# A change to a kernel

A Trainium2 kernel in raw Bass. Each change is traced through the code before it is run; then its result is given, and at the end why.

## The inputs

From the reference program:

~~~python
D_MODEL = 1024
BATCH = 1
SEQ = 512
DEPTH = 1
D_CONV = D_MODEL
CONV_WIDTH = 3
HEAD_DIM = 64
N_HEADS = D_MODEL // HEAD_DIM
N_KV_HEADS = N_HEADS // 8
GROUP = N_HEADS // N_KV_HEADS
WINDOW = 128
BLOCK = 128
N_BUCKETS = 32
MAX_DISTANCE = 128
D_FF = 4 * D_MODEL
EPS = 1e-6
NEG_INF = -1e30
Q_COLS = N_HEADS * HEAD_DIM
KV_COLS = N_KV_HEADS * HEAD_DIM
IN_COLS = 3 * D_CONV + Q_COLS + 2 * KV_COLS + 2 * D_MODEL
SPLITS = (D_CONV, 2 * D_CONV, 3 * D_CONV,
          3 * D_CONV + Q_COLS,
          3 * D_CONV + Q_COLS + KV_COLS,
          3 * D_CONV + Q_COLS + 2 * KV_COLS,
          3 * D_CONV + Q_COLS + 2 * KV_COLS + D_MODEL)
kernel_name = "hybrid_conv_swa_gated_block"
_drawn_inputs = setup_inputs
def setup_inputs(seed: int = 0) -> dict:
    key = jax.random.key(seed)
    ks = jax.random.split(key, 14)
    f32 = jnp.float32
    nrm = lambda k, shape, scale: jax.random.normal(k, shape, f32) * scale
    return {
        "x": nrm(ks[0], (BATCH, SEQ, D_MODEL), 1.0),
        "attn_norm_g": 1.0 + nrm(ks[1], (DEPTH, D_MODEL), 0.05),
        "w_in": nrm(ks[2], (DEPTH, D_MODEL, IN_COLS), D_MODEL ** -0.5),
        "conv_w": nrm(ks[3], (DEPTH, CONV_WIDTH, D_CONV), CONV_WIDTH ** -0.5),
        "w_conv_out": nrm(ks[4], (DEPTH, D_CONV, D_MODEL), D_CONV ** -0.5),
        "attn_sinks": nrm(ks[5], (DEPTH, N_HEADS), 0.5),
        "rel_bias": nrm(ks[6], (N_BUCKETS, N_HEADS), 0.5),
        "w_attn_out": nrm(ks[7], (DEPTH, Q_COLS, D_MODEL), Q_COLS ** -0.5),
        "w_o": nrm(ks[8], (DEPTH, D_MODEL, D_MODEL), D_MODEL ** -0.5),
        "mlp_norm_g": 1.0 + nrm(ks[9], (DEPTH, D_MODEL), 0.05),
        "w_up": nrm(ks[10], (DEPTH, D_MODEL, D_FF), D_MODEL ** -0.5),
        "w_down": nrm(ks[11], (DEPTH, D_FF, D_MODEL), D_FF ** -0.5),
        "final_norm_g": 1.0 + nrm(ks[12], (D_MODEL,), 0.05),
    }
def setup_inputs(seed=0):
    import zlib
    import numpy as np
    out = dict(_drawn_inputs(seed))
    spreads = {}
    factors = {'attn_sinks': 8.0}
    for name, (base, spread) in spreads.items():
        noise = np.random.default_rng([zlib.crc32(name.encode()), seed]).standard_normal(out[name].shape)
        drawn = base * np.exp(spread * noise) if base else spread * noise
        out[name] = __import__('jax').numpy.asarray(drawn.astype(out[name].dtype))
    for name, factor in factors.items():
        out[name] = (out[name] * factor).astype(out[name].dtype)
    return out
~~~

## The kernel

This version passes the check below. Parts that the changes do not touch are left out, as marked.

~~~python
from contextlib import ExitStack
import numpy as np
import concourse.bass as bass
from concourse import mybir
F32 = mybir.dt.float32
F32R = mybir.dt.float32r
ALU = mybir.AluOpType
ACT = mybir.ActivationFunctionType
P = 128
D = 1024
T = 512
KT = D // P
TB = T // P
HEADS, KV, HD = 16, 2, 64
QUADS = 4
WINDOW, BUCKETS, MAX_DIST = 128, 32, 128
FF = 4 * D
EPS, NEG = 1e-6, -1e30
SCALE = HD ** -0.5
COL_B, COL_C, COL_X, COL_Q = 0, D, 2 * D, 3 * D
COL_KV = 4 * D
COL_GC = COL_KV + 2 * KV * HD
COL_GA = COL_GC + D
SC = 256
S_KV = 0
S_MIX = 1
S_OUT = S_MIX + 3 * 4
STAGES = 13
GC, GA, CO, AO, WO = range(5)
M1, N2, M6, M5, M7, M3, N4 = range(7)
# ... lines 31 to 38 stand in the diff
    exact = BUCKETS // 2
    ratio = np.log(np.maximum(n, exact).astype(np.float32) / exact) / np.log(MAX_DIST / exact)
    large = np.minimum(exact + (ratio * (BUCKETS - exact)).astype(np.int32), BUCKETS - 1)
    return np.where(n < exact, n, large)
def weight_slot(s):
    if s == S_KV:
        return 0
    return (1, 0, 2)[(s - S_MIX) % 3]
def raw_slot(c):
    if c < 2 * S_MIX:
        return 2 + c
    return (c - 2 * S_MIX) % 3
def raw_uses(c):
    return sum(raw_slot(x) == raw_slot(c) for x in range(c + 1))
# ... lines 53 to 63 left out
def part_no(s, i):
    return 7 * PARTED.index(s) + i
# ... lines 66 to 77 left out
    before = [m for m in range(n) if slots[m] == slots[n]]
# ... lines 79 to 100 left out
def frees(engine, half, t):
    return sum(FREES[KINDS[x]][half] == engine for x in range(t + 1))
class Pass:
    def __init__(self, reg, first, end):
        self.reg, self.first, self.end = reg, first, end
def at(f, x, step, it):
    if isinstance(it, int):
        return f(x + step * it)
    v = [f(x + step * i) for i in range(it.first, it.end)]
    slope = v[1] - v[0]
    assert all(b - a == slope for a, b in zip(v, v[1:]))
    return it.reg * slope + (v[0] - slope * it.first)
def keys_of(n):
    return ((1,), P) if isinstance(n, int) and n == 0 else ((0, 1), 0)
def index(it):
    return it if isinstance(it, int) else it.reg
def first_of(it):
    return it if isinstance(it, int) else it.first
def build(nc, x, attn_norm_g, w_in, conv_w, w_conv_out, attn_sinks, rel_bias, w_attn_out, w_o,
          mlp_norm_g, w_up, w_down, final_norm_g, out):
    ctx = ExitStack()
    with ctx:
# ... lines 123 to 134 left out
        h = place("h", [P, 2, KT, T], F32R)
        gates = place("gates", [P, 2, KT, T], offset=h_at)
        qa_at = top[0]
        qa = place("qa", [P, KT, T])
        y = place("y", [P, KT, T])
        one_at = top[0]
        bias = place("bias", [P, HEADS, 2 * P])
        qs = place("qs", [P, KT, 2, P], F32R)
        khi = place("khi", [P, KV, T], F32R)
        vnat = place("vnat", [P, TB, KV * HD])
        xn = place("xn", [P, TB, D], offset=one_at)
        mixed = place("mixed", [P, KT, T], offset=one_at)
        hid = place("hid", [P, KT, T], offset=one_at)
        res = place("res", [P, TB, D], offset=one_at + 4 * KT * T)
        top[0] = max(top[0], one_at + 4 * 2 * KT * T)
# ... lines 150 to 155 left out
        slot_at = [two_at + 2 * KT * T * i for i in range(3)] + [one_at + 6 * KT * T, two_at + 6 * KT * T]
        s_hi_tile = [place(f"s_hi_tile{i}", [P, 4, 2 * P], F32R, offset=o) for i, o in enumerate(slot_at)]
        s_lo_tile = [place(f"s_lo_tile{i}", [P, 4, 2 * P], F32R, offset=o + 2 * 4 * 4 * P) for i, o in enumerate(slot_at)]
        top[0] = max(top[0], two_at + 4 * 2 * KT * T)
        top[0] = max(top[0], two_at + 4 * 2 * KT * T)
# ... lines 161 to 170 left out
        gfin = place("gfin", [P, D], offset=ty_at)
# ... lines 172 to 177 left out
        home_raw = [place(f"home_raw{i}", [P, 2048], offset=o) for i, o in enumerate(home_at)]
        home_lo = [place(f"home_lo{i}", [P, 2048], F32R, offset=o) for i, o in enumerate(home_at)]
        high = [place(f"high{i}", [P, 2048], F32R, offset=o) for i, o in enumerate(high_at)]
        h2_at = [h_at, h_at + BUF, qa_at + 2 * BUF, qa_at + 3 * BUF, h_at + 2 * BUF, two[3], h_at + 3 * BUF]
        h2_hi = [place(f"h2_hi{i}", [P, 4, 2 * P], F32R, offset=o) for i, o in enumerate(h2_at)]
        h2_lo = [place(f"h2_lo{i}", [P, 4, 2 * P], F32R, offset=o + BUF // 2) for i, o in enumerate(h2_at)]
        h2_sum = [place(f"h2_sum{i}", [P, 4, 2 * P], offset=o + BUF // 2) for i, o in enumerate(h2_at)]
# ... lines 185 to 187 left out
        hs_hi = [place(f"hs_hi{i}", [P, 4, 2 * P], F32R, offset=o) for i, o in enumerate(hs_at)]
        hs_lo = [place(f"hs_lo{i}", [P, 4, 2 * P], F32R, offset=o + BUF // 2) for i, o in enumerate(hs_at)]
        hs_sum = [place(f"hs_sum{i}", [P, 4, 2 * P], offset=two[2] + BUF // 2 if i == 1 else o + BUF // 2)
                  for i, o in enumerate(hs_at)]
# ... lines 192 to 201 left out
        pcol = place("pcol", [P, 5 * KT])
        rbt = place("rbt", [HEADS, BUCKETS])
        rrow_at = top[0]
        prow = place("prow", [5 * KT, P])
# ... lines 206 to 212 left out
        rms = place("rms", [P, 2, TB])
# ... lines 214 to 216 left out
        rms3 = place("rms3", [P, 3, TB])
# ... lines 218 to 223 left out
        g1, g2 = 0, KT
        bias_rows = nc.dram_tensor("bias_rows", (HEADS, 3 * P), F32)
        h_sums = nc.dram_tensor("h_sums", (4, 2, P, 8 * P), F32)
        pair = [ctx.enter_context(nc.psum_tensor(f"pair{i}", [P, 2, T], F32)) for i in range(4)]
        bank = [pair[i // 2][:, i % 2, :] for i in range(8)]
# ... lines 229 to 233 left out
        B_KV, B_TILE = 2, 2
        Q_REGION = {N2: 0, M5: 2, M3: 2}
        def sem(name):
            return ctx.enter_context(nc.semaphore(name))
        x_in = [sem(f"x_in{b}") for b in range(TB)]
        raw_in = [sem(f"raw_in{i}") for i in range(4)]
        rows_in, table_in, bias_out, bias_in, out_done = (
            sem(n) for n in ("rows_in", "table_in", "bias_out", "bias_in", "out_done"))
        res_in = [sem(f"res_in{i}") for i in range(2)]
        hi_ready, lo_ready = sem("hi_ready"), sem("lo_ready")
        half_ready = [sem(f"half_ready{j}") for j in range(2)]
        free_act = [sem(f"free_act{j}") for j in range(2)]
        free_dve = [sem(f"free_dve{j}") for j in range(2)]
# ... lines 247 to 253 stand in the diff
        q_t1_base, q_t1_in, q_t3_base, q_t3_in, q_t4, q_t2 = (
            sem(n) for n in ("q_t1_base", "q_t1_in", "q_t3_base", "q_t3_in", "q_t4", "q_t2"))
        q_high, q_low, q_prod = sem("q_high"), sem("q_low"), sem("q_prod")
        q_c11, q_c12, q_c22, q_c21 = (sem(n) for n in ("q_c11", "q_c12", "q_c22", "q_c21"))
        q_c11_base, q_c12_base, q_c22_base = (sem(n) for n in ("q_c11_base", "q_c12_base", "q_c22_base"))
        k_hi, vt_done, v_ready, conv1 = sem("k_hi"), sem("vt_done"), sem("v_ready"), sem("conv1")
        qs_hi, qs_ready, vs_hi, vs_ready = sem("qs_hi"), sem("qs_ready"), sem("vs_hi"), sem("vs_ready")
        qk_ready, logits, shift_ready, exp_ready = (sem(n) for n in
                                                    ("qk_ready", "logits", "shift_ready", "exp_ready"))
        tot_ready, rec_ready, p_ready = sem("tot_ready"), sem("rec_ready"), sem("p_ready")
        t_ready, pt_hi, pt_ready, pt_masked, pv_ready, pv_out = (
# ... lines 265 to 287 left out
        gained, gained_late = sem("gained"), sem("gained_late")
        out_early, out_late = [sem(f"out_early{b}") for b in range(TB)], sem("out_late")
# ... lines 290 to 304 left out
        def weights(s, kh, nh):
# ... lines 306 to 308 left out
            elif is_up(s):
                w, row, col = w_up, 0, D * ((s - WO) // 2)
            else:
                w, row, col = w_down, KT * ((s - WO) // 2 - 1), 0
# ... lines 313 to 317 left out
        def corner(i, j):
            return res[:, 2 * i:2 * i + 2, 512 * j:512 * j + 512]
# ... lines 320 to 333 left out
        def sums_before(s):
            return 4 * sum(x != AO for x in PARTED[:PARTED.index(s)]) if s != AO else 0
# ... lines 336 to 361 left out
        def _(sp):
            def load_chunk(c, step, it, src):
                its = [it] if isinstance(it, int) else range(it.first, it.end)
# ... lines 365 to 377 left out
            def load_x(b):
                sp.dma_start(xn[:, b, :], x[b * P:(b + 1) * P, :]).then_inc(x_in[b], 16)
# ... lines 380 to 394 left out
            sp.wait_ge(xt_ready, 8)
# ... lines 396 to 417 left out
            def load_sum(k):
                for part, t in enumerate(gate_part(HS[k])):
                    sp.dma_start(f32(t[:, :, :]), h_sums[k, part, :, :].rearrange("p (k n) -> p k n", k=4)
                                 ).then_inc(hs_in[k], 16)
            def load_residual(i):
                sp.dma_start(res[:, 2 * i:2 * i + 2, :], x[2 * P * (1 - i):2 * P * (2 - i), :].rearrange(
# ... lines 424 to 439 left out
            load_sum(HS.index(M6))
            sp.wait_ge(t_ready, 4 * (TB - 1) + 3)
            load_sum(HS.index(M5))
# ... lines 443 to 446 left out
            load_sum(HS.index(M7))
            sp.wait_ge(pv_out, 4 * TB)
            load_sum(HS.index(M3))
# ... lines 450 to 460 left out
            load_block(WO, 0, 0)
            load_block(WO, 1, 0)
            wait_used(sp, AO, M5)
            load_residual(0)
            wait_used(sp, AO, M3)
            load_block(WO, 1, 1)
            load_residual(1)
            for s in range(WO + 1, STAGES):
                load_blocks(s)
            sp.wait_ge(squared, 4 * 3 + 2)
            sp.dma_start(gfin[:, :], bass.AP(final_norm_g.tensor, 0, [[0, P], [1, D]])).then_inc(gfin_in, 16)
# ... lines 472 to 478 stand in the diff
                else:
                    sp.wait_ge(out_early[b], 1)
                    store(sp, b, early(b))
            sp.wait_ge(out_done, 16 * 2 * TB)
        @block.gpsimd
        def _(pool):
            g = nc.gpsimd
            g.memset(ident[:, :], 0.0).then_inc(ident_step, 1)
            g.memset(eps[:, :], EPS).then_inc(ident_step, 1)
            pool.wait_ge(ident_step, 2)
            g.affine_select(out=ident[:, :], in_=ident[:, :], compare_op=ALU.not_equal, fill=1.0, base=0,
# ... lines 490 to 512 left out
            def store_sum(i):
                pool.wait_ge(hs_ready, H_SUMS[i] + 1)
                k = HS.index(i)
                for part, t in enumerate((hs_hi[k], hs_lo[k])):
# ... lines 517 to 522 left out
            def mask(n, qd):
                for part, done in enumerate((pt_hi, pt_ready)):
# ... lines 525 to 527 left out
            def add_t3(s):
                pool.wait_ge(b12_in, 16 * s) if s else pool.wait_ge(t3_base, 16)
                if s == GA:
                    pool.wait_ge(hs_in[HS.index(M7)], 32)
# ... lines 532 to 558 left out
            def gain(b):
                pool.wait_ge(ss3_ready, b + 1)
                ch = early(b)
                r = res[:, b, 512 * ch:512 * ch + 512]
                g.tensor_tensor(r, r, gfin[:, 512 * ch:512 * ch + 512], ALU.mult).then_inc(gained, 1)
            pool.wait_ge(gfin_in, 16)
            gain(0)
            gain(1)
        N_ZEROED = 1
        @block.tensor
        def _(pe):
            mm = nc.tensor.matmul
            def transposed_strip(s, step, it, t, tstep, rhs, hooks={}):
                first = first_of(it)
                w = wgt[weight_slot(s + step * first)][:, :, :].rearrange("p c (k n) -> p c k n", k=KT)
                quarters = [(j, e) for j in range(2) for e in range(2)]
                for q, (j, e) in enumerate(quarters):
                    if e == 0 and t + tstep * first > 0:
                        who = FREES[KINDS[t - 1 + tstep * first]][j]
# ... lines 578 to 581 left out
                    for k in range(4 * e, 4 * e + 4):
                        half = cols(j * P, P)
                        wh, wl = w[:, 0, k, half], w[:, 1, k, half]
                        mm(bank[j][:, :], wh, rhs[:, 0, k, :], start=(k == 0), stop=False)
                        mm(bank[j][:, :], wh, rhs[:, 1, k, :], start=False, stop=False)
                        last = mm(bank[j][:, :], wl, rhs[:, 0, k, :], start=False, stop=(k == KT - 1))
# ... lines 588 to 591 left out
            def scores(n, qd):
# ... lines 593 to 598 left out
                for i in range(4):
                    head = 4 * qd + i
                    acc = bank[B_SC + i // 2][:, 256 * (i % 2) + lo:256 * (i % 2) + 256]
# ... lines 602 to 606 left out
            def transpose_probs(n, qd):
                wait(pe, p_ready, 4 * n + (qd + 1))
                wait(pe, pt_ready, 4 * n + qd)
                for i in range(4):
                    c = 2 * (i % 2) + i // 2
                    last = nc.tensor.transpose(bank[B_PT][:, c * P:(c + 1) * P], pr[:, qd % 2, i, P:2 * P], ident[:, :])
                last.then_inc(t_ready, 1)
            def values(n, qd):
                wait(pe, pt_ready, 4 * n + (qd + 1))
                if qd == 0:
                    wait(pe, vs_ready, n + 1)
                wait(pe, pv_out, 4 * n + qd)
                kg = qd // 2
                steps = [(kb, part) for kb in reversed(keys_of(n)[0]) for part in range(2)]
                for e, (kb, part) in enumerate(steps):
                    if e == 2:
                        wait(pe, pt_masked, 8 * n + (2 * qd - 6))
                    last = mm(bank[B_PV][:, :], vs[:, kb, kg, :, :].rearrange("p a d -> p (a d)"), pt[:, part, kb, :],
# ... lines 625 to 635 stand in the diff
                        last.then_inc(xt_ready, 1)
            def idle_transposes(n):
                for _ in range(n):
                    nc.tensor.transpose(bank[KT - 2][:, 3 * P:T], ident[:, :], ident[:, :])
            pe.wait_ge(ident_step, 3)
            idle_transposes(25)
            pe.wait_ge(rows_in, 16 * 3)
            nc.tensor.transpose(bank[KT - 1][:, T - 5 * KT:T], prow[:, :], ident[0:5 * KT, 0:5 * KT]).then_inc(par_t, 1)
            x_transposes(0)
            x_transposes(1)
            idle_transposes(2)
            def q_product(i, between={}):
                at_ = Q_ORDER.index(i)
                whi, wlo = (t[:, :].rearrange("p (k n) -> p k n", k=4) for t in (q_hi[at_ % 2], q_lo[i]))
                if i in HS:
                    ahi, alo = hs_hi[HS.index(i)][:, :, :], hs_lo[HS.index(i)][:, :, :]
# ... lines 652 to 654 left out
                for kind in range(3):
# ... lines 656 to 667 left out
                        elif kind == 2:
                            pe.wait_ge(q_low, at_ + 3)
                        if i in HS:
                            if kind == 0:
                                pe.wait_ge(hs_split, H_HIGHS[i] + 1)
                            elif kind == 1:
                                pe.wait_ge(hs_ready, H_SUMS[i] + 1)
                    seen = 0
                    for k, f in order:
                        if i in (M6, M5) and kind == 0 and (k, f) == (2, 0):
                            pe.wait_ge(q_high, {M6: 8, M5: 10}[i])
# ... lines 679 to 685 stand in the diff
                            elif k % 2 == 0:
                                pe.wait_ge(q_low, 2 * at_ + k // 2 + 1)
                        last = mm(acc[:, f, :], w[:, k, f * P:(f + 1) * P], a_[:, k, :],
                                  start=(i in (M1, N2, M5) and kind == 0 and k == 0 and f % 2 == 0),
                                  stop=(kind == 2 and k == 3), skip_group_check=True)
                        if kind == 2 and k == 3 and f % 2 == 1:
                            last.then_inc(q_prod, 1)
                    if kind in between:
                        between[kind]()
            def late_transposes():
                pe.wait_ge(h_ready, 8)
                x_transposes(2)
                x_transposes(3)
            def kv_strip():
                w = wgt[weight_slot(S_KV)][:, :, :].rearrange("p c (k n) -> p c k n", k=KT)
# ... lines 701 to 713 stand in the diff
                        last = mm(acc, wl, h[:, 0, k, :], start=False, stop=end)
                    last.then_inc(half_ready[j], 1)
            q_product(M1)
            q_product(N2, {0: late_transposes})
            kv_strip()
            pe.wait_ge(q_c11_base, 1)
            def value_transposes():
                pe.wait_ge(free_act[0], 1)
                pe.wait_ge(free_dve[1], 1)
                for b in range(TB):
                    last = nc.tensor.transpose(bank[B_VT][:, b * P:(b + 1) * P], ty[:, 1, b * P:(b + 1) * P],
# ... lines 725 to 756 left out
            def residual_transposes(i, j, r):
                for k in range(4):
                    for b in range(2):
                        last = nc.tensor.transpose(four(r)[:, k, b * P:(b + 1) * P],
                                                   res[:, 2 * i + b, 512 * j + k * P:512 * j + (k + 1) * P], ident[:, :])
# ... lines 762 to 772 left out
            def row_transposes():
                pe.wait_ge(rbc_ready, 1)
                pe.wait_ge(h2_raw, 12)
                for b in range(TB):
                    last = nc.tensor.transpose(bank[7][:, b * P:(b + 1) * P], rbc[:, b, :], ident[:, :])
# ... lines 778 to 807 left out
            def product(s, i, fresh, between={}):
# ... lines 809 to 818 left out
                for at_, (b, kind) in enumerate(order):
                    if n == 0 and kind == 0:
                        pe.wait_ge(free_dve[b], frees("D", b, S_OUT - 1))
# ... lines 822 to 825 left out
                    if b == 0:
                        if kind == 0:
# ... lines 828 to 832 left out
                            elif i in HS:
                                pe.wait_ge(hs_in[HS.index(i)], 32)
# ... lines 835 to 943 left out
        def _(act):
# ... lines 945 to 959 left out
            act.dma_start(prow[0:KT, :], attn_norm_g.rearrange("a (k p) -> (a k) p", p=P)).then_inc(rows_in, 16)
            act.dma_start(prow[KT:2 * KT, :], mlp_norm_g.rearrange("a (k p) -> (a k) p", p=P)).then_inc(rows_in, 16)
            act.dma_start(prow[2 * KT:5 * KT, :], conv_w.rearrange("a t (k p) -> (a t k) p", p=P)).then_inc(rows_in, 16)
            act.wait_ge(ident_step, 2)
            a(rms[:, 0, 0:1], eps[:, :], ACT.Sqrt)
            def root(b):
                act.wait_ge(x_in[b], 16)
                n = SQUARED[b]
                a(ta[:, :, :].rearrange("p a n -> p (a n)")[:, 0:n], xn[:, b, 0:n], ACT.Square,
                  accum_out=ssq[:, b:b + 1]).then_inc(sq_done, 1)
                act.wait_ge(sq_done, b + 1)
                if n < D:
                    act.wait_ge(share_done, b + 1)
                a(rms[:, 0, b:b + 1], ssq[:, b:b + 1], ACT.Sqrt, bias=share[:, b:b + 1] if n < D else eps[:, :],
                  scale=1.0 / D).then_inc(root_done, 1)
            def q_high_half(i, e):
                act.wait_ge((q_b11 if i == M1 else q_b21)[e], 16)
                n = 512 if i == M1 else 1024
                for c0 in range(1024 * e, 1024 * e + 1024, n):
                    a(q_hi[Q_ORDER.index(i) % 2][:, cols(c0, n)], q_raw[i][:, cols(c0, n)], ACT.Copy).then_inc(q_high, 1)
            def q_high_t1(e):
                act.wait_ge(q_t1_in, 16)
                act.wait_ge(q_prod, 2 * Q_ORDER.index(N2) + 2)
# ... lines 983 to 985 left out
                act.wait_ge(q_prod, 2)
                for e in range(2):
                    c = cols(1024 * e, 1024)
                    act.wait_ge(q_t2, e + 1)
                    a(q_hi[0][:, c], q_raw[M6][:, c], ACT.Copy).then_inc(q_high, 1)
            def q_high_part(i):
                at_ = Q_ORDER.index(i)
                if i == N4:
                    act.wait_ge(q_t4, 1)
                else:
                    act.wait_ge({M7: q_t3_in, M3: q_b22}[i], 16)
# ... lines 997 to 1014 stand in the diff
            q_high_half(M1, 1)
# ... lines 1016 to 1036 stand in the diff
                a(hs_hi[k][:, :, :], hs_sum[k][:, :, :], ACT.Copy).then_inc(hs_split, 1)
            def q_copy(i, j, of, done, scale=1.0):
                act.wait_ge(q_prod, 2 * Q_ORDER.index(of) + 2)
                if i:
                    act.wait_ge(hs_step, 4)
                a(four_of(qa, i, j), four(Q_REGION.get(of, 3))[:, :, :], ACT.Copy, scale=scale).then_inc(done, 1)
            q_copy(0, 0, M1, q_c11_base)
            sum_high(M7)
            act.wait_ge(half_ready[0], 1)
            a(ty[:, 1, :], bank[B_KV][:, :], ACT.Copy).then_inc(free_act[0], 1)
            sum_high(M6)
            q_high_t2()
# ... lines 1049 to 1054 left out
            for kg in range(KV):
                for up in range(2):
                    a(khi[HD * up:HD * up + HD, kg, :], bank[B_KV + 1][HD * kg:HD * kg + HD, :], ACT.Copy,
# ... lines 1058 to 1067 left out
            def stage_queries(n):
                wait(act, qk_ready, 4 * n)
                act.wait_ge(free_dve[1], frees("D", 1, S_MIX - 1))
                act.wait_ge(free_act[0], frees("A", 0, S_MIX - 1))
                for par in range(2):
                    half = slice(HD * par, HD * par + HD)
                    a(qs[half, :, par, ::-1], qa[half, :, cols(n * P, P)], ACT.Copy).then_inc(qs_hi, 1)
# ... lines 1075 to 1087 left out
            def probs_hi(n, qd):
                wait(act, pv_ready, 4 * n + qd)
                wait(act, t_ready, 4 * n + (qd + 1))
                a(pt[:, 0, 1, :], bank[B_PT][:, :], ACT.Copy).then_inc(pt_hi, 1)
            def lo_share(n, qd):
                wait(act, pv_ready, 4 * n + (qd + 1))
                a(pv_low[:, :], bank[B_PV][HD:2 * HD, :], ACT.Copy).then_inc(low_out, 1)
            def high_part(s, i):
                n, name = unit(s, i), MOVING[i]
                if name in ("T2", "T4"):
                    act.wait_ge(t_sum, 2 * s + ("T2", "T4").index(name) + 1)
# ... lines 1099 to 1108 left out
            def mixer_block(n, it, before):
# ... lines 1110 to 1115 left out
                for j in range(2):
                    act.wait_ge(half_ready[j], at(lambda v: v + 1, S_MIX, 3, it))
                    a(ta[:, j, :], bank[j][:, :], ACT.Copy).then_inc(free_act[j], 1)
# ... lines 1119 to 1165 left out
            def s_high(s, i):
                at_ = part_no(s, i)
                if i in (M1, N2, N4):
                    if s == CO:
                        for j in range(2):
                            act.wait_ge(free_dve[j], frees("D", j, S_OUT - 1))
# ... lines 1172 to 1180 left out
                src, first = four(0) if (s, i) == (WO, N2) else part_source(s, i), 0
                if (s, i) == (WO, N2):
                    first = 2
                    a(s_hi_tile[slot_of(s, i)][:, 0:2, :], src[:, 0:2, :], ACT.Copy).then_inc(o_first, 1)
                a(s_hi_tile[slot_of(s, i)][:, first:4, :], src[:, first:4, :], ACT.Copy).then_inc(s_hi, 1)
# ... lines 1186 to 1194 left out
            def copy_out(s, dst, i, scale=1.0):
                act.wait_ge(prod, 14 * s + 2 * i + 2)
                if s == GC:
                    act.wait_ge(conv1, 6 * TB)
                    for j in range(2):
                        act.wait_ge(free_dve[j], frees("D", j, S_OUT - 1))
# ... lines 1201 to 1298 left out
            def square_part(n, b, ch, ready):
                act.wait_ge(drained, ready)
                wait(act, ss2_ready, n)
                a(ty[:, 0, :], res[:, b, 512 * ch:512 * ch + 512], ACT.Square,
# ... lines 1303 to 1309 left out
            def last_rows(b, ch):
                return pair[region(STAGES - 1, N4)][:, 1, :] if (b, ch) == (3, 0) else res[:, b, 512 * ch:512 * ch + 512]
            def sum_squares(b, ch, part):
                src = last_rows(b, ch) if part else res[:, b, 512 * ch:512 * ch + 512]
# ... lines 1314 to 1320 left out
            a(rms3[:, 1, 0:1], eps[:, :], ACT.Sqrt)
# ... lines 1322 to 1339 left out
            for s in range(WO + 1, STAGES, 2):
                first = s == WO + 1
                high_part(s, N2)
                if first:
# ... lines 1344 to 1347 left out
                if first:
                    h2_high(M6)
                copy_out(s, zc11, M1)
                if first:
# ... lines 1352 to 1355 left out
                if first:
                    act.wait_ge(rr2_step, 1)
                    a(rr2[:, 0, :], ss2[:, 2, :], ACT.Sqrt, bias=eps[:, :], scale=1.0 / D).then_inc(rr2_step, 1)
                if first:
# ... lines 1360 to 1364 left out
                if first:
                    act.wait_ge(rrow_t, 1)
                    a(rrow[:, :], bank[7], ACT.Copy).then_inc(rrow_ready, 1)
# ... lines 1368 to 1399 left out
            a(rms3[:, 0, :], ss3[:, 0, :], ACT.Identity, bias=eps[:, :], scale=1.0 / D).then_inc(root3_part, 1)
            act.wait_ge(root3_part, 1)
            def root_of(b):
                if b < 3:
                    act.wait_ge(drained, drained_before(STAGES - 1) + 6 + b)
                else:
                    wait_used(act, STAGES - 1, N4)
                act.wait_ge(ss3_ready, TB + b)
                sum_squares(b, 1 - early(b), 1)
                act.wait_ge(ss3_ready, TB + b + 1)
                a(rms3[:, 1, b:b + 1], ss3[:, 1, b:b + 1], ACT.Sqrt, bias=rms3[:, 0, b:b + 1],
                  scale=1.0 / D).then_inc(root3_done, 1)
            def scale_early(b):
# ... lines 1413 to 1419 stand in the diff
                  scale=rms3[:, 2, b:b + 1]).then_inc(out_early[b], 1)
            root_of(0)
            root_of(1)
            scale_early(0)
            root_of(2)
            scale_early(1)
            root_of(3)
            scale_early(3)
            act.wait_ge(out_early[3], 1)
            act.dma_start(out[rows_of(3), 512:D], res[:, 3, 512:D]).then_inc(out_done, 16)
        @block.vector
        def _(dve):
# ... lines 1432 to 1435 left out
                    wait(dve, hi_ready, at(lambda w: 2 * w + e + 1, s, step, it))
                    w = wgt[weight_slot(s1)]
                    v.tensor_tensor(w[:, 1, 1024 * e:1024 * e + 1024], raw[raw_slot(2 * s1 + e)][:, :],
                                    f32(w[:, 0, 1024 * e:1024 * e + 1024]), ALU.subtract).then_inc(lo_ready, 1)
            def share_of_squares(b):
                n = D - SQUARED[b]
                dve.wait_ge(x_in[b], 16)
                v.tensor_tensor_reduce(out=ty[:, b, 0:n], in0=xn[:, b, D - n:D], in1=xn[:, b, D - n:D], scale=1.0 / D,
                                       scalar=EPS, op0=ALU.mult, op1=ALU.add, accum_out=share[:, b:b + 1]
                                       ).then_inc(share_done, 1)
            def scale_x(b):
# ... lines 1447 to 1453 stand in the diff
                v.tensor_tensor(q_lo[i][:, c], q_raw[i][:, c], f32(q_hi[at_ % 2][:, c]), ALU.subtract).then_inc(q_low, 1)
            def q_low_part(i):
                at_ = Q_ORDER.index(i)
                dve.wait_ge(q_high, {M6: 8, M5: 10}.get(i, at_ + 7))
                if i == M6:
# ... lines 1459 to 1482 stand in the diff
            scale_x(1)
            dve.wait_ge(par_t, 1)
            v.tensor_copy(pcol[:, :], bank[KT - 1][:, T - 5 * KT:T]).then_inc(par_ready, 1)
            dve.wait_ge(par_ready, 1)
# ... lines 1487 to 1498 stand in the diff
            late_low(0)
            lo_chunks(S_KV, chunks=(0,))
            late_low(1)
            lo_chunks(S_KV, chunks=(1,))
            late_low(2)
            late_low(3)
            def h_part(part, i, j):
                return f32(four_of(h[:, part, :, :], i, j))
# ... lines 1507 to 1513 stand in the diff
            def h_s2():
                step_done(2)
                dve.wait_ge(wide, 8)
                v.scalar_tensor_tensor(out=hs_sum[1][:, :, :], in0=four_of(qa, 1, 1), scalar=-1.0, in1=hs_sum[0][:, :, :],
                                       op0=ALU.mult, op1=ALU.subtract).then_inc(hs_step, 1)
            def h_s1():
                v.tensor_tensor(hs_sum[2][:, :, :], four_of(qa, 1, 0), four_of(qa, 1, 1), ALU.subtract).then_inc(hs_step, 1)
            def h_s4():
                step_done(3)
                v.tensor_tensor(hs_sum[3][:, :, :], h_part(0, 0, 1), hs_sum[1][:, :, :], ALU.add).then_inc(hs_step, 1)
                step_done(5)
                v.tensor_tensor(hs_sum[3][:, :, :], hs_sum[3][:, :, :], h_part(1, 0, 1), ALU.add).then_inc(hs_step, 1)
            def sum_low(i):
                dve.wait_ge(hs_split, H_HIGHS[i] + 1)
                k = HS.index(i)
# ... lines 1529 to 1537 left out
            def q_add(i, j, of, base, done, op):
                dve.wait_ge(base, 1)
                dve.wait_ge(q_prod, 2 * Q_ORDER.index(of) + 2)
# ... lines 1541 to 1559 left out
            for kg in range(KV):
                src = slice(HD * kg, HD * kg + HD)
                dve.wait_ge(k_hi, 2 * kg + 2)
                for up in range(2):
                    i = v.scalar_tensor_tensor(out=klo[HD * up:HD * up + HD, kg, :], in0=bank[B_KV + 1][src, :],
                                               scalar=SCALE, in1=f32(khi[src, kg, :]), op0=ALU.mult,
# ... lines 1566 to 1570 left out
            v.tensor_copy(vnat[:, :, :], bank[B_VT][:, :].rearrange("p (b n) -> p b n", b=TB)).then_inc(v_ready, 1)
            def stage_queries(n):
                for par in range(2):
                    half, other = slice(HD * par, HD * par + HD), slice(HD - HD * par, 2 * HD - HD * par)
                    wait(dve, qs_hi, 2 * n + (par + 1))
                    v.tensor_tensor(qs[other, :, par, ::-1], qa[half, :, cols(n * P, P)], f32(qs[half, :, par, ::-1]),
# ... lines 1577 to 1582 left out
            def add_bias(n, qd):
                wait_apart(dve, qk_ready, 4 * n + (qd + 1))
                _, lo = keys_of(n)
                for i in range(4):
                    head = 4 * qd + i
                    i_ = v.tensor_tensor_reduce(
                        out=pr[:, qd % 2, i, lo:2 * P],
                        in0=bank[B_SC + i // 2][:, 256 * (i % 2) + lo:256 * (i % 2) + 256],
# ... lines 1591 to 1594 left out
                v.tensor_scalar(neg_m[:, qd % 2, :], top_m[:, qd % 2, :], -1.0, None, ALU.mult)
# ... lines 1596 to 1600 left out
            def normalise(n, qd):
# ... lines 1602 to 1607 left out
                for i in range(4):
                    w = pr[:, s, i, P:2 * P]
                    i_ = v.tensor_scalar(w, w, rec[:, s, i:i + 1], None, ALU.mult)
                i_.then_inc(p_ready, 1)
            def probs_lo(n, qd):
                wait(dve, pt_hi, 4 * n + (qd + 1))
                v.tensor_tensor(pt[:, 1, 1, :], bank[B_PT][:, :], f32(pt[:, 0, 1, :]), ALU.subtract).then_inc(pt_ready, 1)
            def attention_out(n, qd):
                wait_apart(dve, low_out, 4 * n + (qd + 1))
                for par in range(2):
                    hi, lo = (t[0:HD, 256 * par:256 * par + 256].rearrange("p (a n) -> p a n", a=2)[:, :, ::-1]
                              for t in (bank[B_PV], pv_low))
                    i = v.tensor_tensor(qa[HD * par:HD * par + HD, 2 * qd:2 * qd + 2, cols(n * P, P)], hi, lo, ALU.add)
                i.then_inc(pv_out, 1)
            def conv(n, it, j):
                dve.wait_ge(half_ready[j], at(lambda w: w + 1, S_MIX + 1, 3, it))
                dve.wait_ge(free_act[j], at(lambda w: frees("A", j, w), S_MIX, 3, it))
                v.tensor_tensor(tz[:, j, 2:T + 2], bank[j][:, :], ta[:, j, :], ALU.mult).then_inc(free_dve[j], 1)
                dve.wait_ge(free_dve[j], at(lambda w: frees("D", j, w), S_MIX + 1, 3, it))
                def tap(i):
                    return pcol[:, cols(n * 2 + (j + (2 + i) * KT), 1)]
                v.tensor_scalar(ty[:, j, :], tz[:, j, 2:T + 2], tap(2), None, ALU.mult).then_inc(conv1, 1)
                for i in (1, 0):
                    dve.wait_ge(conv1, n * 6 + (3 * j + 2 - i))
                    v.scalar_tensor_tensor(out=ty[:, j, :], in0=tz[:, j, i:T + i], scalar=tap(i), in1=ty[:, j, :],
                                           op0=ALU.mult, op1=ALU.add).then_inc(conv1, 1)
            def conv_gate(n, it, j):
                dve.wait_ge(half_ready[j], at(lambda w: w + 1, S_MIX + 2, 3, it))
                wait(dve, conv1, n * 6 + (3 * j + 3))
                v.tensor_tensor(y[:, cols(n * 2 + j, 1), :], bank[j][:, :].rearrange("p (a n) -> p a n", a=1),
                                ty[:, j:j + 1, :], ALU.mult).then_inc(free_dve[j], 1)
# ... lines 1639 to 1667 left out
            def mixer_block(n, it, before):
                first = before is None
                if not first:
# ... lines 1671 to 1674 left out
                if not first:
                    attention_out(before, 2)
                add_bias(n, 0)
                if not first:
                    probs_lo(before, 3)
                lo_chunks(S_MIX + 2, 3, it)
                if not first:
# ... lines 1682 to 1696 left out
                if first:
# ... lines 1698 to 1719 left out
            def s3(s):
                if s == CO:
                    for j in range(2):
                        dve.wait_ge(free_dve[j], frees("D", j, S_OUT - 1))
# ... lines 1724 to 1730 left out
            def s2(s):
# ... lines 1732 to 1736 left out
                v.scalar_tensor_tensor(out=sum_of(s, 2)[:, :, :], in0=a_part(s, 1, 1), scalar=-1.0, in1=a_part(s, 1, 0),
                                       op0=ALU.mult, op1=ALU.subtract).then_inc(sums(s), 1)
# ... lines 1739 to 1753 left out
            def drain_n4(s, b):
# ... lines 1755 to 1757 left out
                r = res[:, 2 + b, 0:512]
                v.tensor_tensor(r, r, pair[region(s, N4)][:, b, :], ALU.add).then_inc(drained, 1)
            def add_residual():
# ... lines 1761 to 1763 left out
                v.tensor_tensor(acc, acc, res[:, 3, 0:512], ALU.add).then_inc(rested, 1)
            def drain_last_m3(b):
# ... lines 1766 to 1768 left out
                r = res[:, b, 512:D]
# ... lines 1770 to 1774 left out
            def h2_s3_s2():
# ... lines 1776 to 1778 left out
                v.scalar_tensor_tensor(out=h2_sum[M6][:, :, :], in0=h2_a22[:, :, :], scalar=-1.0, in1=h2_sum[M7][:, :, :],
                                       op0=ALU.mult, op1=ALU.subtract).then_inc(h2_sums, 1)
# ... lines 1781 to 1814 left out
            def gate_conv(at_):
# ... lines 1816 to 1818 left out
                v.tensor_tensor(u, u, src[:, :, :], ALU.mult).then_inc(gated, 1)
            def gate_attn(at_):
# ... lines 1821 to 1823 left out
                v.tensor_tensor(u, u, src[:, :, :], ALU.mult).then_inc(weighed, 1)
# ... lines 1825 to 1829 left out
            def relu(s, at_):
# ... lines 1831 to 1837 left out
                v.scalar_tensor_tensor(out=z[:, :, :], in0=src[:, :, :], scalar=0.0, in1=factors, op0=ALU.max,
                                       op1=ALU.mult).then_inc(relu_done, 1)
# ... lines 1840 to 1974 left out
            def factor(b):
                dve.wait_ge(root3_done, b + 1)
                v.reciprocal(rms3[:, 2, b:b + 1], rms3[:, 1, b:b + 1]).then_inc(fin_step, 1)
            def gain(b):
                dve.wait_ge(ss3_ready, b + 1)
                ch = early(b)
                r = res[:, b, 512 * ch:512 * ch + 512]
                v.tensor_tensor(r, r, gfin[:, 512 * ch:512 * ch + 512], ALU.mult).then_inc(gained_late, 1)
            def scale_late(b):
                dve.wait_ge(fin_step, b + 1)
                ch = 1 - early(b)
                r = res[:, b, 512 * ch:512 * ch + 512]
                src = pair[region(STAGES - 1, N4)][:, 1, :] if b == 3 else r
                v.scalar_tensor_tensor(out=r, in0=src, scalar=rms3[:, 2, b:b + 1], in1=gfin[:, 512 * ch:512 * ch + 512],
                                       op0=ALU.mult, op1=ALU.mult).then_inc(out_late, 1)
# ... lines 1990 to 2036 left out
                    drain_last_m3(0)
                s_low(s + 1, N4)
                low_part(s + 1, N4)
                if last:
                    drain_last_m3(1)
                else:
                    sum_t2(s + 2)
                    drain(s + 1, 4 + more, 0, 1, M3, ALU.add)
                    low_part(s + 2, M1)
                    sum_t4(s + 2)
            factor(0)
# ... lines 2048 to 2063 stand in the diff
    import concourse.bacc as bacc
    from concourse.bass_utils import run_bass_kernel_spmd
    nc = bacc.Bacc("TRN2", target_bir_lowering=False, num_devices=1)
    arrays, args = {}, []
    for name in INPUTS:
        v = np.ascontiguousarray(inputs[name])
        arrays[f"in_{name}"] = v
        t = nc.dram_tensor(f"in_{name}", v.shape, mybir.dt.from_np(v.dtype), kind="ExternalInput").ap()
        drop = name in ("x", "w_in", "w_conv_out", "w_attn_out", "w_o", "w_up", "w_down")
        args.append(t.rearrange("a b c -> (a b) c") if drop else t)
    result = nc.dram_tensor("out_0", (1, T, D), F32, kind="ExternalOutput").ap()
    build(nc, *args, result.rearrange("a b c -> (a b) c"))
    r = run_bass_kernel_spmd(nc, [arrays], core_ids=[0])
    return r.results[0]["out_0"]
~~~

## The check

Each version is built for the chip and then run in the instruction-level simulator with its race detector on. The run must end, and the outputs must be finite and agree with the reference within bounds. A version can fail by a data race, a semaphore race, a deadlock, NaN or inf, wrong values, a read of memory that it has not written, or a refusal by the build. The simulator fills memory that was never written with NaN and refuses most reads of bytes that still belong to an earlier tile.

## Change 1, to the kernel above

~~~diff
--- before.py
+++ after.py
@@ -31,8 +31,7 @@
 MOVING = ("B11", "B21", "T2", "T1", "T3", "B22", "T4")
 H_SUMS = {M6: 0, M5: 1, M7: 2, M3: 3}
 H_HIGHS = {M7: 0, M6: 1, M5: 2, M3: 3}
-LATE_TILES = (0, 4, 1, 5, 2, 6, 3, 7)
-KV_ORDER = (0, 1, 4, 5, 2, 6, 3, 7)
+XN_PARTS = (1, 2, 1, 2)
 SQUARED = (D // 2, 3 * D // 4, D, D)
 def t5_bucket(dist):
     n = np.maximum(dist, 0)
@@ -247,7 +246,7 @@
         ident_step, zeroed, ext_step = sem("ident_step"), sem("zeroed"), sem("ext_step")
         par_t, par_ready = sem("par_t"), sem("par_ready")
         sq_done, rms_step, xn_ready, xt_ready = sem("sq_done"), sem("rms_step"), sem("xn_ready"), sem("xt_ready")
-        h_hi, h_ready = sem("h_hi"), sem("h_ready")
+        h_first, h_hi, h_ready = sem("h_first"), sem("h_hi"), sem("h_ready")
         wide, share_done = sem("wide"), sem("share_done")
         q_b11, q_b21 = ([sem(f"{n}{e}") for e in range(2)] for n in ("q_b11_", "q_b21_"))
         q_b22 = sem("q_b22")
@@ -472,7 +471,7 @@
             def store(eng, b, ch):
                 eng.dma_start(out[rows_of(b), 512 * ch:512 * ch + 512],
                               res[:, b, 512 * ch:512 * ch + 512]).then_inc(out_done, 16)
-            for b, late in ((0, 1), (0, 0), (1, 1), (1, 0), (2, 1), (3, 1), (2, 0)):
+            for b, late in ((0, 1), (0, 0), (1, 1), (1, 0), (2, 1), (2, 0), (3, 1)):
                 if late:
                     sp.wait_ge(out_late, b + 1)
                     store(sp, b, 1 - early(b))
@@ -625,11 +624,12 @@
                               start=(e == 0), stop=(e == len(steps) - 1))
                 last.then_inc(pv_ready, 1)
             def tile_place(k):
-                return bank[B_TILE + k % 4][:, 2 * P * (k // 4):2 * P * (k // 4) + 2 * P]
+                return bank[B_TILE + k // 2][:, 2 * P * (k % 2):2 * P * (k % 2) + 2 * P]
             def x_transposes(b):
-                pe.wait_ge(xn_ready, b + 1)
                 for n in range(4):
-                    for k in (n, n + 4):
+                    if n % (4 // XN_PARTS[b]) == 0:
+                        pe.wait_ge(xn_ready, sum(XN_PARTS[:b]) + n // (4 // XN_PARTS[b]) + 1)
+                    for k in (2 * n, 2 * n + 1):
                         last = nc.tensor.transpose(tile_place(k)[:, P * (b % 2):P * (b % 2) + P],
                                                    xn[:, b, k * P:(k + 1) * P], ident[:, :])
                     if b % 2:
@@ -679,7 +679,7 @@
                         if early_ and k + 1 > seen:
                             seen = k + 1
                             if kind == 0:
-                                pe.wait_ge(h_hi, 4 * at_ + k + 1)
+                                pe.wait_ge(h_hi if at_ else h_first, k + 1)
                                 pe.wait_ge(q_high, k + 1 if i == M1 else 4 + k // 2 + 1)
                             elif kind == 1:
                                 pe.wait_ge(h_ready, 4 * at_ + k + 1)
@@ -701,13 +701,13 @@
                 for j in range(2):
                     if j:
                         pe.wait_ge(wide, 4)
-                    for at_, k in enumerate(KV_ORDER):
+                    for k in range(KT):
                         if j == 0:
                             pe.wait_ge(lo_ready, k // 4 + 1)
-                            pe.wait_ge(h_ready, 8 + max(LATE_TILES.index(k), 1) + 1)
+                            pe.wait_ge(h_ready, 8 + max(k, 1) + 1)
                         half = cols((1 - j) * P, P)
                         wh, wl = w[:, 0, k, half], w[:, 1, k, half]
-                        first, end = at_ == 0, at_ == KT - 1
+                        first, end = k == 0, k == KT - 1
                         acc = bank[B_KV + j][:, :]
                         mm(acc, wh, h[:, 0, k, :], start=first, stop=False)
                         mm(acc, wh, h[:, 1, k, :], start=False, stop=False)
@@ -997,18 +997,18 @@
                 act.wait_ge(q_prod, 2 * (at_ - 2) + 2)
                 a(q_hi[at_ % 2][:, :], q_raw[i][:, :], ACT.Copy).then_inc(q_high, 1)
             def tile_of(k):
-                return bank[B_TILE + k % 4][:, 2 * P * (k // 4):2 * P * (k // 4) + 2 * P]
-            def tile_high(half, at_, k):
-                act.wait_ge(xt_ready, 4 * half + k % 4 + 1)
+                return bank[B_TILE + k // 2][:, 2 * P * (k % 2):2 * P * (k % 2) + 2 * P]
+            def tile_high(half, k):
+                act.wait_ge(xt_ready, 4 * half + k // 2 + 1)
                 a(h[:, 0, k, cols(2 * P * half, 2 * P)], tile_of(k), ACT.Copy, scale=pcol[:, g1 + k:g1 + k + 1]
                   ).then_inc(h_hi, 1)
-            def tile_whole(at_, k):
-                if at_ > 1:
-                    act.wait_ge(h_ready, 8 + 2 * (at_ // 2) + 2)
+            def tile_whole(k):
+                if k > 1:
+                    act.wait_ge(h_ready, 8 + 2 * (k // 2) + 2)
                 a(qa[:, k, cols(2 * P, 2 * P)], tile_of(k), ACT.Copy, scale=pcol[:, g1 + k:g1 + k + 1]).then_inc(wide, 1)
             def late_high(n):
-                for at_ in (2 * n, 2 * n + 1):
-                    tile_high(1, at_, LATE_TILES[at_])
+                for k in (2 * n, 2 * n + 1):
+                    tile_high(1, k)
             root(0)
             root(1)
             q_high_half(M1, 0)
@@ -1016,21 +1016,20 @@
             root(2)
             act.wait_ge(par_ready, 1)
             for k in range(4, 8):
-                act.wait_ge(h_ready, k - 3)
-                tile_high(0, k, k)
+                tile_high(0, k)
             q_high_half(N2, 0)
             q_high_half(N2, 1)
             root(3)
             late_high(0)
-            tile_whole(0, 0)
-            tile_whole(1, 4)
+            tile_whole(0)
+            tile_whole(1)
             hi_chunks(S_KV, chunks=(0,))
             late_high(1)
             hi_chunks(S_KV, chunks=(1,))
             late_high(2)
             late_high(3)
-            for k in (1, 5, 2, 3, 6, 7):
-                tile_whole(LATE_TILES.index(k), k)
+            for k in range(2, KT):
+                tile_whole(k)
             def sum_high(i):
                 act.wait_ge(hs_step, {M7: 2, M6: 3, M5: 4, M3: 6}[i])
                 k = HS.index(i)
@@ -1413,7 +1412,7 @@
                 if b < 2:
                     act.wait_ge(gained, b + 1)
                 else:
-                    act.wait_ge(gained_late, b - 1)
+                    act.wait_ge(gained_late, 1)
                 act.wait_ge(fin_step, b + 1)
                 ch = early(b)
                 a(res[:, b, 512 * ch:512 * ch + 512], res[:, b, 512 * ch:512 * ch + 512], ACT.Copy,
@@ -1447,7 +1446,10 @@
                 dve.wait_ge(root_done, b + 1)
                 v.reciprocal(rms[:, 1, b:b + 1], rms[:, 0, b:b + 1]).then_inc(rms_step, 1)
                 dve.wait_ge(rms_step, b + 1)
-                v.tensor_scalar(xn[:, b, :], xn[:, b, :], rms[:, 1, b:b + 1], None, ALU.mult).then_inc(xn_ready, 1)
+                n = D // XN_PARTS[b]
+                for c0 in range(0, D, n):
+                    v.tensor_scalar(xn[:, b, c0:c0 + n], xn[:, b, c0:c0 + n], rms[:, 1, b:b + 1], None, ALU.mult
+                                    ).then_inc(xn_ready, 1)
             def q_low_half(i, e):
                 at_, c = Q_ORDER.index(i), cols(1024 * e, 1024)
                 dve.wait_ge(q_high, 2 * e + 2 if i == M1 else 4 + e + 1)
@@ -1459,24 +1461,24 @@
                     dve.wait_ge(q_prod, 2)
                 v.tensor_tensor(q_lo[i][:, :], q_raw[i][:, :], f32(q_hi[at_ % 2][:, :]), ALU.subtract).then_inc(q_low, 1)
             def tile_of(k):
-                return bank[B_TILE + k % 4][:, 2 * P * (k // 4):2 * P * (k // 4) + 2 * P]
+                return bank[B_TILE + k // 2][:, 2 * P * (k % 2):2 * P * (k % 2) + 2 * P]
             def tile_high(k):
-                dve.wait_ge(xt_ready, k + 1)
+                dve.wait_ge(xt_ready, k // 2 + 1)
                 v.tensor_scalar(h[:, 0, k, 0:2 * P], tile_of(k), pcol[:, g1 + k:g1 + k + 1], None, ALU.mult
-                                ).then_inc(h_hi, 1)
-            def tile_low(half, at_, k):
-                if half:
-                    dve.wait_ge(h_hi, 8 + 2 * (at_ // 2) + 2)
-                    if at_ < 2:
-                        dve.wait_ge(wide, 2)
+                                ).then_inc(h_first, 1)
+            def tile_low(half, k):
+                if half or k >= 4:
+                    dve.wait_ge(h_hi, 8 * half - 4 + 2 * (k // 2) + 2)
                 else:
-                    dve.wait_ge(h_hi, at_ + 1)
+                    dve.wait_ge(h_first, k + 1)
+                if half and k < 2:
+                    dve.wait_ge(wide, 2)
                 t = cols(2 * P * half, 2 * P)
                 v.scalar_tensor_tensor(out=h[:, 1, k, t], in0=tile_of(k), scalar=pcol[:, g1 + k:g1 + k + 1],
                                        in1=f32(h[:, 0, k, t]), op0=ALU.mult, op1=ALU.subtract).then_inc(h_ready, 1)
             def late_low(n):
-                for at_ in (2 * n, 2 * n + 1):
-                    tile_low(1, at_, LATE_TILES[at_])
+                for k in (2 * n, 2 * n + 1):
+                    tile_low(1, k)
             share_of_squares(0)
             share_of_squares(1)
             scale_x(0)
@@ -1487,12 +1489,12 @@
             for k in range(4):
                 tile_high(k)
             for k in range(4):
-                tile_low(0, k, k)
+                tile_low(0, k)
             q_low_half(M1, 0)
             q_low_half(M1, 1)
             scale_x(2)
             for k in range(4, 8):
-                tile_low(0, k, k)
+                tile_low(0, k)
             scale_x(3)
             q_low_half(N2, 0)
             q_low_half(N2, 1)
@@ -1507,7 +1509,7 @@
             def step_done(n):
                 dve.wait_ge(hs_step, n)
             def h_s3():
-                dve.wait_ge(wide, 6)
+                dve.wait_ge(wide, 4)
                 v.tensor_tensor(hs_part[:, :, :], h_part(0, 0, 0), four_of(qa, 1, 0), ALU.subtract).then_inc(hs_step, 1)
                 step_done(1)
                 v.tensor_tensor(hs_sum[0][:, :, :], hs_part[:, :, :], h_part(1, 0, 0), ALU.add).then_inc(hs_step, 1)
@@ -2048,16 +2050,16 @@
             dve.wait_ge(gfin_in, 16)
             scale_late(0)
             drain_n4(STAGES - 1, 0)
-            gain(2)
             factor(1)
             gain(3)
             scale_late(1)
             factor(2)
             scale_late(2)
+            r = res[:, 2, 512:D]
+            v.scalar_tensor_tensor(out=r, in0=r, scalar=rms3[:, 2, 2:3], in1=gfin[:, 512:D], op0=ALU.mult,
+                                   op1=ALU.mult).then_inc(out_early[2], 1)
             factor(3)
             scale_late(3)
-            dve.wait_ge(gained_late, 1)
-            v.tensor_scalar(res[:, 2, 512:D], res[:, 2, 512:D], rms3[:, 2, 2:3], None, ALU.mult).then_inc(out_early[2], 1)
 INPUTS = ["x", "attn_norm_g", "w_in", "conv_w", "w_conv_out", "attn_sinks", "rel_bias", "w_attn_out", "w_o",
           "mlp_norm_g", "w_up", "w_down", "final_norm_g"]
 def kernel(**inputs):
~~~

### Trace

1. Hunks in order.
 - Constants: `LATE_TILES` and `KV_ORDER` go, `XN_PARTS = (1, 2, 1, 2)` comes.
 - New semaphore `h_first`.
 - SP store order: (2,0) now before (3,1).
 - PE `tile_place`: tile k moves from bank 2+k%4, half k//4, to bank 2+k//2, half k%2. `x_transposes` waits `xn_ready` by parts and takes tiles 2n, 2n+1.
 - `q_product` kind 0 early wait: `h_first` for M1, `h_hi` for N2, value k+1.
 - `kv_strip`: k in natural order, `h_ready` 8+max(k,1)+1.
 - ACT: `tile_of`, `tile_high`, `tile_whole`, `late_high`, the front sequence, and `scale_early`'s wait.
 - DVE: `scale_x` in parts, `tile_of`, `tile_high` on `h_first`, `tile_low`, `late_low`, `h_s3` waiting `wide` 4, and the tail, where `gain(2)` goes and one fused instruction signals `out_early[2]`.

2. `xn_ready` counts. DVE `scale_x(b)` increments XN_PARTS[b] times: b=0 one (total 1), b=1 two (3), b=2 one (4), b=3 two (6). PE waits sum(XN_PARTS[:b]) + n//(4//parts) + 1. b=0: n=0 only (n%4==0), value 1. b=1: n=0 gives 2, n=2 gives 3. b=2: n=0 gives 4. b=3: n=0 gives 5, n=2 gives 6. For b=1, n=0,1 read tiles 0..3, columns 0..511, which is part 0; n=2,3 read columns 512..1023. One engine (DVE) increments, in queue order. Other printed waits on `xn_ready`: none. SP waits `xt_ready` 8, which still totals 4 for b=1 and 4 for b=3, so 8 means all x transposes are done. This agrees.

3. Early tile banks against other engines. Tiles k use banks 2+k//2: (0,1) bank 2, (2,3) bank 3, (4,5) bank 4, (6,7) bank 5. DVE reads tiles 0-3 by `tile_high(k)` after xt_ready k//2+1: k=0,1 wait 1, k=2,3 wait 2. PE by n=0 has tiles 0,1 done for b=1, incrementing to 1. Correct. ACT reads tiles 4..7 after k//2+1 = 3,3,4,4. Correct. Can ACT and DVE touch one bank together? In the first half, DVE has banks 2,3 for k<4 and ACT has banks 4,5. DVE `tile_low(0,k)` for k=4..7 reads banks 4,5 after `h_hi` 8*0-4+2*(k//2)+2: k=4 gives 2, k=5 gives 2, k=6 gives 4, k=7 gives 4. ACT increments `h_hi` 1,2,3,4 for tiles 4,5,6,7. So bank 4 is read by DVE after both ACT reads of bank 4, bank 5 likewise. This is why the wait is paired. ACT's removed `h_ready` k-3 wait existed because tile k and tile k-4 shared a bank; with new places that sharing is gone.
 PE against readers in the first half: x_transposes(1) n=0 writes bank 2, then n=1 bank 3, while DVE may read bank 2. The four transposes of n=0 (b=1) are complete at xt_ready 1. Different banks afterwards. This closes.

4. Idle transposes and parameter transposes. `idle_transposes` writes bank[KT-2] = bank 6, `prow` goes to bank 7. Neither is in 2..5. The first product's `acc` lines are left out; M1 and N2 regions: `Q_REGION.get(i,3)` gives M1 region 3 (banks 6,7), N2 region 0 (banks 0,1). DVE copies pcol from bank 7 before `par_ready`; M1 waits `h_first` 1, which DVE issues after waiting `par_ready` 1. PE's M1 write to bank 7 thus follows the pcol read. Idle writes and M1 are on the one PE queue in order. Clean.

5. `h_first` for M1. `at_ = Q_ORDER.index(M1)`; the old code used 4*at_+k+1 with M1 first, N2 second, as the order of issue shows. M1 (at_=0): `h_first` k+1 for k=0..3. DVE tile_high(k) increments h_first to 1..4. M1's operand is h blocks for k 0..3 in columns 0..255: the old code waited h_hi 1..4, which DVE's tile_high gave. N2 (at_=1): now h_hi k+1, where ACT gives tiles 4..7 → 1..4. Old was 4+k+1. So the operand tiles 4+k agree. Kind 1 waits h_ready 4*at_+k+1: DVE tile_low order 0..3 then 4..7; matches. M1 uses sum of A11? The KT blocks are only the first half columns, whose name is B11 for M1 with A11, and B21 with A12: tiles 0-3 and 4-7. Good.

6. `h_hi` totals: old counts included four from DVE. Now ACT only: 4 in the first half, then 8 late, 12. Printed waits on h_hi: `tile_low(1,k)`: 8-4+2*(k//2)+2 = 6,6,8,8,10,10,12,12. ACT late_high(0) does tiles 0,1 → 6; (1) → 8; (2) → 10; (3) → 12. Match. Any other h_hi wait lies in an unprinted region, if anywhere. The race aspect improves: formerly two engines incremented h_hi, now one each.

7. Late half, PE. `late_transposes` waits h_ready 8, so DVE's first-half reads of all tiles are finished, and ACT's first-half reads precede (tile_low waited h_hi). It writes columns 0..127 of each tile (b=2), then 128..255 (b=3). Banks 2..5 again. Does N2 region 0 conflict? banks 0,1, no. M1 6,7, no. Late transposes run after kind 0 of N2, whose h_ready 8 needs DVE tile_low(0,7), needing h_hi 4 from ACT, before ACT's q_high N2 halves; PE kind 0 of N2 waits q_high 5,5,6,6 via 4+k//2+1, from q_high_half(N2). ACT order: root(2), par_ready, tile_high 4..7, q_high N2, root(3). root(3) is SQUARED D so no share wait. x_in b=3 loads independent. DVE: scale_x(2) waits root_done 3, from ACT root(2), before tile_high; fine. scale_x(3) waits root_done 4; ACT root(3) comes after q_high N2, which waits DMA and nothing in DVE after scale_x(3). No cycle.

8. Late tile reads, bank ordering. ACT late_high(0): tiles 0,1 (bank 2), wait xt_ready 4+0+1 = 5. Then tile_whole(0), (1) read bank 2 again. `tile_whole(k)` for k≤1 has no h_ready wait; DVE tile_low(1,0/1) waits wide 2. So ACT reads bank 2 four times, wide=2, then DVE reads tiles 0,1 (h_ready 9,10). Good. ACT late_high(1): tiles 2,3 bank 3, h_hi 8. DVE tile_low(1,2) waits h_hi 8, then reads bank 3. late_high(2): bank 4, DVE after h_hi 10. late_high(3): bank 5, after 12. Then tile_whole(2..7): waits h_ready 8+2*(k//2)+2: k=2,3 → 12, k=4,5 → 14, k=6,7 → 16. DVE late_low(1) makes 12, (2) 14, (3) 16. So ACT rereads bank 3 after DVE's reads of bank 3. All pairs ordered.

9. Does PE write these banks while they are read? kv_strip writes bank[B_KV+j]: bank 2 for j=0, bank 3 for j=1. j=0 begins with k=0: h_ready 8+1+1 = 10, after DVE's reads of tiles 0,1 in bank 2, and ACT's bank-2 reads precede those through wide 2. Bank 2 free. PE's own late transposes precede. j=1 waits `wide` 4: tile_whole(2), (3), i.e. bank 3's last reads; tile_whole(2) waits h_ready 12, DVE's reads of bank 3 done. Bank 3 is free. kv_strip operands: j=0 k waits h_ready 8+k+1, k=7 → 16; low part of tile k, whose high precedes. j=1 reuses them after h_ready 16 was waited by the same queue. `lo_ready` k//4+1: k=0..3 → 1, 4..7 → 2, matching DVE's lo_chunks order and the weight chunks by halves of k. start at k=0, stop at k=7. Deadlock check: j=1 needs wide 4, ACT after late_high(3), hi_chunks(S_KV); late_high(3) waits xt_ready 8, which PE gives before kv_strip, and the lines of hi_chunks are left out. DVE lo_chunks chunk 0 waits hi_ready 1 after late_low(0), and ACT gives it after tile_whole(1), no dependence on DVE beyond. Closed.

10. Banks 4,5 are next written by products in region 2 (M5, M3). M5's first matmul lies behind HS waits: hs_split H_HIGHS[M5]+1 = 3, from ACT sum_high(M5), issued after ACT's tile_whole loop on the same queue, and waiting hs_step 4, which needs DVE step with `wide` 8. `h_s2` waits wide 8. So all eight tile_whole reads completed before M5. B_VT and M7 are behind kv_strip and HS waits as well; M7 goes to region 3 by default, banks 6,7.

11. `h_s3` waits wide 4: reads four_of(qa,1,0), with i=1 the second half of T and j=0 tiles 0..3. wide counts tile_whole in order 0,1,2,...: 4 means tiles 0..3. Old order 0,4,1,5,2,3 needed 6. Correct. Does four_of's argument order mean that? h_part(0,0,0) minus it, A11 - A21, and old 6 = tiles {0,4,1,5,2,3} contains 0..3; consistent. h_s2 uses (1,1) after wide 8; h_s1 follows. `q_copy(0, 0, M1, ...)` writes four_of(qa,0,0), first half columns, a different region; with i set `q_copy` waits hs_step 4.

12. Does DVE stall: h_s3 on DVE after late_low(3); wide 4 from ACT after h_ready 12. No cycle. xn storage: xn aliases bias; SP waits xt_ready 8, unchanged meaning.

13. Legality of scale_x parts: columns 512 fp32, in place, same start quadrants. Rotation of in-place halves is disjoint. Chained read of rms waits rms_step. Fine. `h` and `gates` alias not altered.

14. Tail. gained_late: now only DVE gain(3), total 1. ACT scale_early(b) for b≥2 waits 1; called for 0,1,3 only. Old gain(2)=1, gain(3)=2, wait for b=3 was 2; now 1. Gain(3) waits ss3_ready 4. Correct. scale_early(3) then waits fin_step 4 from factor(3). Each `factor(b)` increments fin_step.

15. New fused instruction on res[:,2,512:D]: early(2) must be 1; old code's tail line used 512:D with gain(2), so early(2)=1. The values were x*g*rms, now x*rms*g in one: same formula. It reads rms3[:,2,2:3], written by factor(2); scale_late(2) before it waits fin_step 3 on the DVE queue, so the write is seen. Who still reads res[:,2,512:D]? ACT sum_squares(2, early(2), 0), reading raw values; old gain(2) waited ss3_ready 3. Now the fused write waits fin_step 3 → root3_done 3 → root_of(2), issued after ss3_ready TB+2+1. So the square read completed. Writers of those values: drain_last_m3 and others, `drained` on the DVE queue; is the same-engine read-after-write ordered by a semaphore? ACT's sum_squares(2) read waits on drains (lines left out), and DVE waits on root3_done 3 transitively. Ordered.
 gfin: DVE waited gfin_in 16. scale_late(2) touches columns 0..511 of block 2, disjoint.

16. Store: SP sequence: (2,1) out_late 3, store half 0; (2,0): out_early[2] 1, now before (3,1) out_late 4. DVE issues the fused operation before factor(3), so no block. ACT stores (3) itself; `out_done` total: 7 SP + 1 ACT = 8 = 2*TB, the same. out_late order 0,1,2,3 intact. factor(3) waits root3_done 4 from root_of(3), which depends on wait_used and ss3_ready, not on out_early[2]. ACT scale_early(1) waits gained 2 and fin_step 2. No cycle.

17. Does ACT's root_of(3) read something DVE's moved gain(3) changes? gain(3) waits ss3_ready 4, after the early square of block 3; root_of(3) reads the other half via pair. It sits at the same place as before relative to factor(1), merely without gain(2) ahead. `add_residual` in the pair bank is untouched.

18. PSUM flags: transposes overwrite, and x_transposes b=2 into bank halves clears bits only. M5 keeps start at k=0; M3 in region 2 accumulates after M5 with no start, as before. N2's start, bank 0/1. The bits in banks 2,3 are reset by kv_strip's start at k=0. Values for h: tile k's columns hold transposed blocks at P*(b%2), same as before. No fault found.

19. Weighing: the riskiest access is PE's kv_strip write into bank 2 at k=0, right after ACT and DVE read the late tiles there; `pe.wait_ge(h_ready, 8 + max(k, 1) + 1)` = 10 together with `dve.wait_ge(wide, 2)` closes it. Remaining doubt lies in left-out lines that might use `h_hi` or `xn_ready` counts. The forecast is a pass.

Verdict before the run: it passes the check (chance of passing: 88 in 100).

### Result

The version passed the check. It also gave the right result on a Trainium2 chip.

## Why change 1 passed

A near version failed with a semaphore race:

~~~text
SemaphoreRace: Activation (I-5295) increments semaphore 132:h_hi from 4 to 5 and is not ordered after PE (I-656)'s wait for it >= 1, which can be met by DVE (I-6361) (incremented it to 1) and also by this update: on hardware the wait may pass after either.
~~~

From that version to this one:

~~~diff
--- before.py
+++ after.py
@@ -247,5 +247,5 @@
         par_t, par_ready = sem("par_t"), sem("par_ready")
         sq_done, rms_step, xn_ready, xt_ready = sem("sq_done"), sem("rms_step"), sem("xn_ready"), sem("xt_ready")
-        h_hi, h_ready = sem("h_hi"), sem("h_ready")
+        h_first, h_hi, h_ready = sem("h_first"), sem("h_hi"), sem("h_ready")
         wide, share_done = sem("wide"), sem("share_done")
         q_b11, q_b21 = ([sem(f"{n}{e}") for e in range(2)] for n in ("q_b11_", "q_b21_"))
@@ -680,5 +680,5 @@
                             seen = k + 1
                             if kind == 0:
-                                pe.wait_ge(h_hi, 4 * at_ + k + 1)
+                                pe.wait_ge(h_hi if at_ else h_first, k + 1)
                                 pe.wait_ge(q_high, k + 1 if i == M1 else 4 + k // 2 + 1)
                             elif kind == 1:
@@ -1466,7 +1466,10 @@
                 dve.wait_ge(xt_ready, k // 2 + 1)
                 v.tensor_scalar(h[:, 0, k, 0:2 * P], tile_of(k), pcol[:, g1 + k:g1 + k + 1], None, ALU.mult
-                                ).then_inc(h_hi, 1)
+                                ).then_inc(h_first, 1)
             def tile_low(half, k):
-                dve.wait_ge(h_hi, 8 * half + 2 * (k // 2) + 2)
+                if half or k >= 4:
+                    dve.wait_ge(h_hi, 8 * half - 4 + 2 * (k // 2) + 2)
+                else:
+                    dve.wait_ge(h_first, k + 1)
                 if half and k < 2:
                     dve.wait_ge(wide, 2)
~~~

The weakest place is the first product's wait for `h[:, 0, k, 0:2 * P]`. Tiles 0 to 3 come from DVE, tiles 4 to 7 from ACT. The change removes `act.wait_ge(h_ready, k - 3)`. In the passing kernel that wait put ACT's increments after DVE's `tile_low`, which DVE's queue issues after all four `tile_high`; so `h_hi` already stood at 4 when ACT added to it.

Without it nothing printed puts ACT's `tile_high(0, 4)` after DVE's `tile_high(0)`. The near version still had both engines increment `h_hi`, and PE waited for `h_hi` >= 1. Its message names that pair: DVE raised it to 1, and ACT's update from 4 to 5 could meet the same wait. PE could then have started M1 with tile 0 unwritten (not run on the chip).

`h_first` gives each semaphore one incrementing engine: M1 waits `h_first` 1 to 4, N2 waits `h_hi` 1 to 4, and `tile_low` waits `h_first` k + 1 for k < 4, then `h_hi` 2, 2, 4, 4, and 6 to 12 in the late half. The rule, that an increment which a wait did not count must not be able to meet that wait in place of one it counted, comes from the message; the counts come from the code.

The trace in hindsight. The forecast was right. Steps 5 and 6 decide it: they recount `h_first` and `h_hi` correctly, and step 6 sees one incrementing engine for each. Step 3 says the removed wait "existed because tile k and tile k-4 shared a bank"; it also kept ACT's `h_hi` increments behind DVE's four, so that half of its job went unexamined there. The same step counts "four transposes of n=0 (b=1)"; the loop `for k in (2 * n, 2 * n + 1)` issues two, and bank 2 holds four only with the two of b=0, which precede them on the same queue, so its conclusion stands. Step 15 lists "drain_last_m3" among the writers of `res[:, 2, 512:D]`; its printed calls take 0 and 1 and use `res[:, b, 512:D]`. Step 4 rested on an `acc` line left out, step 9 on unprinted `hi_chunks` lines, step 10 on unprinted bank names. The simulator found no fault from hidden `h_hi` or `xn_ready` waits, the doubt in step 19; the chip run gave the right result.

To carry over. When a wait is removed because a bank is no longer shared, check whether it also ordered two engines' increments of one semaphore; if so, each wait on that semaphore that can be met by one engine's increment and also by the other's needs a cure, such as a single incrementing engine or another ordering.
